# A change to a kernel

A Trainium2 kernel in raw Bass. Each change is traced through the code before it is run; then its result is given, and at the end why.

## The inputs

From the reference program:

~~~python
D_MODEL = 1024
BATCH = 1
SEQ = 256
DEPTH = 2
CHUNK = 64
N_META = 16
N_PAD = CHUNK - N_META
N_MIXERS = 2
RMS_EPS = 1e-6
L2_EPS = 1e-6
GDN_QK_HEADS = 8
GDN_V_HEADS = 16
GDN_HEAD_DIM = 128
GDN_CONV = 4
GDN_KEY_DIM = GDN_QK_HEADS * GDN_HEAD_DIM
GDN_VAL_DIM = GDN_V_HEADS * GDN_HEAD_DIM
GDN_QKV_DIM = 2 * GDN_KEY_DIM + GDN_VAL_DIM
GDN_IN = GDN_QKV_DIM + GDN_VAL_DIM + 2 * GDN_V_HEADS
ML_HEADS = 4
ML_QK_DIM = 128
ML_V_DIM = 256
ML_GATE_CAP = 15.0
ML_QK_TOT = ML_HEADS * ML_QK_DIM
ML_V_TOT = ML_HEADS * ML_V_DIM
ML_IN = 2 * ML_QK_TOT + 2 * ML_V_TOT + 2 * ML_HEADS
FFN_DIM = 2816
FFN_CONV = 3
N_GDN_LAYERS = (DEPTH + 1) // 2
N_ML_LAYERS = DEPTH // 2
DEPTH_2 = 1
MEM_LEN = 256
CHUNK_2 = 128
SG_GROUPS = 8
SG_GROUP_DIM = 64
SG_WIDTH = SG_GROUPS * SG_GROUP_DIM
MLA_HEADS = 8
MLA_NOPE = 64
MLA_ROPE = 32
MLA_V = 64
MLA_QK = MLA_NOPE + MLA_ROPE
MLA_Q_RANK = 384
MLA_KV_RANK = 256
MLA_WIDTH = MLA_HEADS * MLA_V
MEM_HEADS = 4
MEM_HEAD_DIM = 128
N_BRANCH = 3
def setup_inputs(seed=0):
    out = dict(first_inputs(seed))
    for name, value in second_inputs(seed + 1).items():
        if name != "x":
            out[name + "_2"] = value
    return out
def setup_inputs(seed=0):
    import zlib
    import numpy as np
    out = dict(_drawn_inputs(seed))
    spreads = {}
    factors = {'ffn_conv_b': 4.093,
     'ffn1_norm_2': 5.904,
     'mix_norm_2': 5.487,
     'b_gate_2': 8.0,
     'sg_ln_g_2': 22.352,
     'sg_ln_b_2': 47.763,
     'sg_b_2': 3.609,
     'mla_cq_norm_2': 8.0,
     'mla_ckv_norm_2': 8.0,
     'mla_q_norm_2': 8.0,
     'mla_k_norm_2': 8.0,
     'mem_norm_2': 8.0,
     'mem_q_norm_2': 8.0,
     'mem_k_norm_2': 8.0,
     'ffn2_norm_2': 6.057}
    for name, (base, spread) in spreads.items():
        noise = np.random.default_rng([zlib.crc32(name.encode()), seed]).standard_normal(out[name].shape)
        drawn = base * np.exp(spread * noise) if base else spread * noise
        out[name] = __import__('jax').numpy.asarray(drawn.astype(out[name].dtype))
    for name, factor in factors.items():
        out[name] = (out[name] * factor).astype(out[name].dtype)
    return out
~~~

## The kernel

This version passes the check below. Parts that the changes do not touch are left out, as marked.

~~~python
from contextlib import ExitStack
import numpy as np
import concourse.bass as bass
from concourse import mybir
F32 = mybir.dt.float32
F32R = mybir.dt.float32r
I32 = mybir.dt.int32
ALU = mybir.AluOpType
ACT = mybir.ActivationFunctionType
AX_X = mybir.AxisListType.X
P = 128
D = 1024
DB = D // P
SEQ = 256
META = 16
T = META + SEQ
TILES = [(0, META), (META, P), (META + P, P)]
HQ, HV = 8, 16
# ... lines 19 to 21 left out
MLA_H, NOPE, ROPE, QK = 8, 64, 32, 96
# ... lines 23 to 38 left out
MIXED = (T, T - LIVE)
FED = (T, SEQ)
# ... lines 41 to 61 left out
        self.name, self.slabs, self.parts, self.per_product, self.blocks, self.split = name, slabs, parts, per_product, blocks, split
        self.products = slabs * parts // per_product
        self.turn = SLOTS * per_product if parts < BANKS and per_product > 1 else SLOTS
def plan():
    out, slab, product, part = {}, 0, 0, 0
# ... lines 67 to 89 left out
    at = 0
    for name, n in sizes:
        table[name] = (at, n)
# ... lines 93 to 108 left out
    def sem(self, name):
        if name not in self.sems:
            self.sems[name] = self.make_sem(name)
        return self.sems[name]
    def begin(self, name):
        self.pos[name] = 0
    def inc(self, ins, name, step=None):
        self.pos[name] = self.pos.get(name, 0) + 1
        if step is not None:
            key = (name, step)
            assert self.seen.get(key, self.pos[name]) == self.pos[name], key
            self.seen[key] = self.pos[name]
        self.seen[name] = max(self.seen.get(name, 0), self.pos[name])
        return ins.then_inc(self.sem(name), 1)
    def value(self, name, step, turn=0):
        per = self.counts.get(name, 1)
        at = per if step == "last" else self.counts.get((name, step), 1)
# ... lines 126 to 128 left out
    def at(self, name, step="last", turn=0):
        return self.sem(name), self.value(name, step, turn)
    def own(self, eng, name, turn=0):
        n = self.pos.get(name, 0)
        if n > 0:
            eng.wait_ge(self.sem(name), n if isinstance(turn, int) and turn == 0 else turn * self.counts.get(name, 1) + n)
def program(nc, x_t, meta_t, mem_t, positions, stream, consts, params, sg_w_t, sg_bias, out_t, counts):
    with ExitStack() as ctx:
# ... lines 137 to 141 left out
        S = Steps(make_sem, counts)
# ... lines 143 to 145 left out
        with nc.sbuf_tensor("w_spare", [P, 2 * SPLIT_SLOTS * SLOT], F32) as t:
            spare = t
# ... lines 148 to 159 left out
        ps = [ctx.enter_context(nc.psum_tensor(f"bank{i}", [P, 512], F32))[:, :] for i in range(8)]
        def cn(name, lo=0, n=None):
            at, size = CONST_COLS[name]
            return Cn[:, at + lo:at + lo + (size if n is None else n)]
# ... lines 164 to 166 left out
        def area(at, *shape, of=None):
            n = int(np.prod(shape))
            v = (work if of is None else of)[:, at:at + n]
            if len(shape) == 2:
                v = v.rearrange("p (a b) -> p a b", b=shape[1])
            if len(shape) == 3:
                v = v.rearrange("p (a b c) -> p a b c", b=shape[1], c=shape[2])
            return v
        ident, ones = cn("ident"), cn("ones")
# ... lines 176 to 179 left out
        x_in = [S.sem(f"x_in{half}") for half in range(2)]
# ... lines 181 to 199 left out
        def split_slab(eng, which, s, ph=None, i=None):
# ... lines 201 to 204 left out
            if which == "hi":
# ... lines 206 to 208 left out
                eng.activation(w_hi[:, slot, 0:size], raw_w, ACT.Copy).then_inc(hi_done, 1)
            else:
                eng.wait_ge(hi_done, at(SLOTS, s + 1))
                eng.tensor_tensor(w_lo[:, slot, 0:size], raw_w, w_hi[:, slot, 0:size].bitcast(F32), ALU.subtract).then_inc(lo_done, 1)
# ... lines 213 to 217 left out
        def each_product(eng, name, size, body, table=None, turns=None, split=None, late=None, lag=0, between=None,
# ... lines 219 to 279 left out
        def stream_pe(pe, name, x, n, between=None, lead=0, after_block=None, after_lead=None):
            ph = PLAN[name]
            kb = ph.blocks // ph.parts
            def slab(j, i, looped):
# ... lines 284 to 341 left out
        A_HI, A_LO = (area(A_AT + i * DB * A_STEP, DB, A_STEP, of=work_r) for i in range(2))
        A2_HI, A2_LO = (area(A2_AT + i * DB * SEQ, DB, SEQ, of=work_r) for i in range(2))
        STEPS = 8
        def split_act(act, use, src, hi, blocks, n, ready=None):
# ... lines 346 to 352 left out
        def split_dve(dve, use, src, hi, lo, blocks, n):
            S.begin("x_lo")
            per = blocks // STEPS
            for i in range(STEPS):
                k = slice(per * i, per * i + per)
                dve.wait_ge(*S.at("x_hi", i, use))
                S.inc(dve.tensor_tensor(lo[:, k, 0:n], src[:, k, 0:n], hi[:, k, 0:n].bitcast(F32), ALU.subtract), "x_lo", i)
        def split_input(pe, hi, lo, n, arrive=None):
# ... lines 361 to 367 left out
        def by_step(pe, use, per=1):
            return lambda k: pe.wait_ge(*S.at("x_lo", k // per, use)) if k % per == 0 else None
# ... lines 370 to 379 left out
        def norm_act(act, use, src, blocks, n, width, ready=None, kind="norm", table=True):
# ... lines 381 to 387 left out
            act.wait_ge(*S.at(f"{kind}_pe", "sums", use))
# ... lines 389 to 391 left out
        def square_sums_pool(pool, turn, kind, use, n):
            S.begin("square_sums")
            for k in range(1, DB - 1):
                pool.wait_ge(*S.at(f"{kind}_act", f"sq{k}", use))
# ... lines 396 to 398 left out
        def norm_pooled_pe(pe, turn, kind, use, n):
# ... lines 400 to 402 left out
            pe.wait_ge(*S.at(f"{kind}_act", f"sq{DB - 1}", use))
            S.inc(pe.matmul(stat[kind][:, 0:n], ones, sq[:, DB - 1, 0:n], start=False, stop=True), f"{kind}_pe", "sums")
        def norm_pe(pe, use, blocks, n, kind="norm"):
            S.begin(f"{kind}_pe")
            for k in range(blocks):
                pe.wait_ge(*S.at(f"{kind}_act", f"sq{k}", use))
                mm = pe.matmul(stat[kind][:, 0:n], ones, sq[:, sq_at[kind] + k, 0:n], start=(k == 0), stop=(k == blocks - 1))
            S.inc(mm, f"{kind}_pe", "sums")
        def input_sum_pe(pe, use, k, n=SEQ):
            pe.wait_ge(*S.at("pre_act", f"sq{k}", use))
# ... lines 413 to 416 left out
        def norm_dve(dve, use, n, src, gain, dst, blocks, add=None, kind="norm", after=None):
            S.begin(f"{kind}_dve")
            dve.wait_ge(*S.at(f"{kind}_act", "rms", use))
            S.inc(dve.reciprocal(rms_of[kind][:, 0, 0:n], rms_of[kind][:, 1, 0:n]), f"{kind}_dve", "rstd")
            dve.wait_ge(*S.at(f"{kind}_dve", "rstd", use))
            if add is not None:
                S.begin("norm_add")
            for k in range(blocks + (1 if after is None else 2)):
# ... lines 425 to 427 left out
                if add is not None and 1 <= k <= blocks:
                    dve.wait_ge(*S.at(f"{kind}_dve", f"k{k - 1}", use))
# ... lines 430 to 432 left out
        rrow = sb("rrow", [HV, 2, T])
        def rown_squares(act, squares):
            for src, dst in squares:
                act.activation(dst, src, ACT.Square).then_inc(S.sem("rown_squares"), 1)
        def rown_act(act, use, squares, n, rows, scale, eps, table=True):
            S.begin("rown_act")
            rown_squares(act, squares)
            if table:
                act.preload_act_table(ACT.Sqrt)
            act.wait_ge(*S.at("rown_pe", "sums", use))
            if use:
                act.wait_ge(*S.at("rown_dve", "rows", use - 1))
            S.inc(act.activation(rrow[0:rows, 1, 0:n], ps[5 if use == 3 else 4][0:rows, 0:n], ACT.Sqrt, bias=eps[0:rows, :], scale=scale), "rown_act", "root")
        def rown_dve(dve, use, n, rows):
            S.begin("rown_dve")
            dve.wait_ge(*S.at("rown_act", "root", use))
            S.inc(dve.reciprocal(rrow[0:rows, 0, 0:n], rrow[0:rows, 1, 0:n]), "rown_dve", "rows")
        def rown_pe(pe, use, sqr, blocks, per_row, n, rows):
            S.begin("rown_pe")
# ... lines 452 to 458 stand in the diff
                mm = pe.matmul(ps[5 if use == 3 else 4][0:rows, 0:n], cn("row_of", 15 - h, rows)[0:src.shape[0], :], src,
                               start=(k == 0), stop=(k == blocks - 1))
            S.inc(mm, "rown_pe", "sums")
        qkv = area(0, 32, T)
        raw_c = area(8704, 4, T + 3)
        conv_y = area(8704 + 4 * (T + 3), 4, T)
# ... lines 465 to 471 stand in the diff
        qn = area(8704 + 4352, 2, T)
        kn = area(8704 + 4896, 2, T)
        qd = area(8704 + 5440, 4, T)
# ... lines 475 to 479 left out
        sqw = sq[:, :, :].rearrange("p a b -> p (a b)")
        names = ["vb", "nkbe", "ktl", "A0T", "attn", "X", "XT", "Am"]
        def tile4(v):
            return v.rearrange("p (a b) -> p a b", b=P)
        buf = {2: {n: area(par0 + 512 * i, 4, P) for i, n in enumerate(names)},
# ... lines 485 to 498 stand in the diff
        hid_hi, hid_lo = (area(i * FB * T, FB, T, of=work_r) for i in range(2))
        hid1_hi, hid1_lo = (area(i * FB * SEQ, FB, SEQ, of=work_r) for i in range(2))
        f_at = 2 * FB * T
# ... lines 502 to 517 left out
        scr_o = nc.dram_tensor("rows_scratch_o", (HV, T), F32, kind="Internal").ap()
# ... lines 519 to 529 left out
        def rows_act(act):
# ... lines 531 to 539 left out
            act.wait_ge(*S.at("rows_dve", "diff"))
# ... lines 541 to 564 left out
        def rows_pe(pe):
            pe.wait_ge(*S.at("rows_dve", "rows"))
            for c, (t0, n) in enumerate(TILES):
                for q, r in enumerate((R_BETA, R_G, R_EGL, R_NBEG)):
                    mm = pe.transpose(PSB[0:n, (c * 4 + q) * HV:(c * 4 + q + 1) * HV], row[r][:, t0:t0 + n], ident[0:HV, 0:HV])
            S.inc(mm, "rows_pe")
        def cols_dve(dve):
            dve.wait_ge(*S.at("rows_pe"))
            for c, (t0, n) in enumerate(TILES):
                src = PSB[0:n, c * 64:c * 64 + 64].rearrange("p (a b) -> p a b", b=HV)
                S.inc(dve.tensor_copy(colv[0:n, c, :, :], src[:, 0:3, :]), "cols_dve")
                S.inc(dve.tensor_copy(colb[0:n, c, :], src[:, 3, :]), "cols_dve")
        CONV_AHEAD = 4
        at, n = PARAM_COLS["gdn_conv"]
        gdn_taps = Pm[:, at:at + n].rearrange("p (b t) -> p b t", t=4)
        def qkv_act(act):
            def project(un):
                act.wait_ge(*S.at("qkv_dve", turn=un.u))
                act.wait_ge(*S.at("qkv_act", turn=un.u))
                un.ready(act)
                act.activation(raw_c[:, un.j % 4, 3:T + 3], un.bank()[:, 0:T], ACT.Copy)
                un.free(act.activation(conv_y[:, un.j % 4, :], un.bank()[:, 0:T], ACT.Copy, scale=gdn_taps[:, un.u, 3:4]))
            def silu(un):
# ... lines 588 to 594 stand in the diff
                un.was_read(dve)
                y, r = conv_y[:, un.j % 4, :], raw_c[:, un.j % 4, :]
                for t in (0, 1, 2):
# ... lines 598 to 604 stand in the diff
            return ps[4 * (c % 2) + i]
        def two(v):
            return v.unsqueeze(2).broadcast_to([v.shape[0], v.shape[1], 2, v.shape[-1]])
        def by2(v):
            return v.rearrange("p (a b) n -> p a b n", b=2)
        def over(v, n):
            return v.unsqueeze(1).broadcast_to([v.shape[0], n, v.shape[-1]])
        def down(v, n):
            return v.unsqueeze(2).broadcast_to([v.shape[0], v.shape[1], n])
        def first_pool(pool):
            inc = lambda ins, step=None: S.inc(ins, "first_pool", step)
            pool.wait_ge(*S.at("rows_dve", "rows"))
# ... lines 617 to 630 stand in the diff
                    pool.wait_ge(*S.at("first_dve", "XT0"))
# ... lines 632 to 677 stand in the diff
                act.wait_ge(*S.at("first_pe", f"Y{l}"))
                inc(act.activation(c0["Y"], ps[7][0:META, 0:256].rearrange("p (a b) -> p a b", b=META), ACT.Copy), f"Y{l}")
# ... lines 680 to 690 stand in the diff
            pe.wait_ge(*S.at("first_dve", "kn"))
            for h in range(HQ):
# ... lines 693 to 703 stand in the diff
            inc(mm, "X")
            for l in range(1, L0):
                pe.wait_ge(*S.at("first_pool", f"Am{l}"))
                if l == 1:
                    pe.wait_ge(*S.at("first_act", "X"))
                pe.wait_ge(*S.at("first_dve", f"XT{l - 1}"))
# ... lines 710 to 734 stand in the diff
        def fetch_norm_rows(pool, t):
            pool.dma_start(bc[:, 0:4, :].rearrange("p (a b) t -> p a b t", b=2),
                           on_all(scratch, t * (2 * T), (8 * T, 2), (T, 2), (1, T))).then_inc(S.sem("bc_in"), 16)
        def ahead_kn(dve, t):
            S.begin("ahead_dve")
            dve.wait_ge(S.sem("bc_in"), t * 32 + 32)
            qk = work[:, 0:16 * T].rearrange("p (s g h t) -> p s g h t", s=2, h=2, t=T)
            S.inc(dve.tensor_tensor(qn, qk[:, 0, t, :, :], bc[:, 0:2, :], ALU.mult), "ahead_dve")
            S.inc(dve.tensor_tensor(kn, qk[:, 1, t, :, :], bc[:, 2:4, :], ALU.mult), "ahead_dve", "kn")
        def ahead_diff(dve, t):
            for c in (1, 2):
                t0, n = TILES[c]
                S.inc(dve.tensor_tensor(buf[c]["dec"], bc[:, 8:12, t0:t0 + n], over(cn("causal")[:, 0:P], 4), ALU.add), "ahead_dve")
            for c in (1, 2):
                S.own(dve, "ahead_dve", t)
                g_col = colv[:, c, 1, :].rearrange("p (g h) -> p g h", h=4)[:, t, :]
                S.inc(dve.tensor_tensor(buf[c]["dec"], buf[c]["dec"], down(g_col, P), ALU.subtract), "ahead_dve", f"diff{c}")
# ... lines 752 to 755 left out
        def ahead_exp(act, t):
            for c in (1, 2):
                act.wait_ge(*S.at("ahead_dve", f"diff{c}", t))
                S.inc(act.activation(buf[c]["dec"], buf[c]["dec"], ACT.Exp), "ahead_act", f"dec{c}")
        def ahead_beta(pool, t):
            S.begin("ahead_pool")
            for c in (1, 2):
                t0, n = TILES[c]
                pool.wait_ge(*S.at("ahead_act", f"dec{c}", t))
                S.inc(pool.tensor_tensor(buf[c]["decb"], buf[c]["dec"], bc[:, 4:8, t0:t0 + n], ALU.mult), "ahead_pool", f"decb{c}")
# ... lines 766 to 787 left out
        def group_dve(dve, g, last):
# ... lines 789 to 793 left out
            half = lambda v, i: tile4(v)[:, 2 * i:2 * i + 2, :]
            for c in CHUNKS:
                B = buf[c]
                dve.wait_ge(*S.at("scan_pe", f"kk{c}", g))
                dve.wait_ge(*S.at("ahead_pool", f"decb{c}", g))
# ... lines 799 to 803 left out
            def attn(c):
                B = buf[c]
                inc(dve.tensor_tensor(by2(B["attn"]), two(half(bank(c, 3), 0)), by2(B["dec"]), ALU.mult))
            def keys(c, name, scale):
                inc(dve.tensor_tensor(by2(buf[c][name]), two(half(bank(c, 3), 1)), by2(down(scale, P)), ALU.mult), f"{name}{c}")
# ... lines 809 to 835 left out
            inc(dve.tensor_tensor(St2, St2, tile4(bank(1, 3)), ALU.add), "S")
        def group_act(act, g, last):
# ... lines 838 to 840 left out
            for c in CHUNKS:
                B = buf[c]
                act.wait_ge(*S.at("scan_pe", f"tok{c}", g))
# ... lines 844 to 875 left out
        def group_pe(pe, g):
# ... lines 877 to 880 left out
            pe.wait_ge(*S.at("ahead_dve", "kn", g))
# ... lines 882 to 942 left out
            for c in CHUNKS:
# ... lines 944 to 948 left out
                for h in H4:
                    pe.matmul(bank(c, 1)[:, col(h)], B["XT"][:, h, :], B["vb"][:, h, :], start=True, stop=False)
# ... lines 951 to 953 left out
                if c == 1:
                    for h in H4:
                        mm = pe.matmul(bank(c, 3)[:, col(h)], B["ktl"][:, h, :], B["X"][:, h, :], start=True, stop=True)
                    inc(mm, "S")
                pe.wait_ge(*S.at("scan_pool", "qd", g))
                for h in H4:
                    pe.matmul(bank(c, 2)[:, col(h)], state[:, h, :], qd[:, h, t0:t0 + n], start=True, stop=False)
                    mm = pe.matmul(bank(c, 2)[:, col(h)], B["X"][:, h, :], B["attn"][:, h, :], start=False, stop=True)
                inc(mm, f"o{c}")
        GROUPS = 4
        def scan_pool(pool):
            first_pool(pool)
            ahead_beta(pool, 0)
            with pool.Fori(0, GROUPS - 1) as g:
                group_pool(pool, g, False)
# ... lines 969 to 976 stand in the diff
        def scan_act(act):
# ... lines 978 to 991 stand in the diff
        def scan_done(eng):
            eng.wait_ge(S.sem("group_out"), GROUPS + 1)
            eng.wait_ge(*S.at("scan_dve", "S", GROUPS - 1))
            eng.wait_ge(*S.at("scan_pool", turn=GROUPS - 1))
        def gate_pool(pool):
            pool.wait_ge(*S.at("rown_dve", "rows", 1))
            pool.dma_start(scr_o, rrow[:, 0, :]).then_inc(S.sem("o_rows_out"), 16)
            pool.wait_ge(S.sem("o_rows_out"), 16)
            pool.dma_start(obc, on_all(scr_o, 0, (T, HV), (1, T))).then_inc(S.sem("o_rows_in"), 16)
        def gate_act(act):
            def body(un):
                un.ready(act)
                act.wait_ge(*S.at("gate_dve", turn=un.u))
                un.free(act.activation(zs[:, un.j % 4, :], un.bank()[:, 0:T], ACT.Silu))
            each_product(act, "gdn_z", 1, body, ACT.Silu, split="hi")
        def gate_dve(dve):
            def body(un):
                S.begin("gate_dve")
                dve.wait_ge(S.sem("o_rows_in"), 16)
                o = qkv[:, 16 + un.u, :]
# ... lines 1012 to 1017 left out
        def evac_mix_act(act, name, n):
            def body(un):
# ... lines 1020 to 1032 left out
        def conv_up_act(act, layer):
            taps, bias = ffn_params(layer)
            w = FED[layer]
            def project(un):
# ... lines 1037 to 1043 left out
            def silu(un):
# ... lines 1045 to 1049 left out
        def conv_up_dve(dve, layer):
            taps, bias = ffn_params(layer)
            n, w, at = MIXED[layer], FED[layer], (2, 0)[layer]
            def body(un):
# ... lines 1054 to 1059 left out
            def late(un):
# ... lines 1061 to 1072 left out
        def conv_up_pool(pool, layer):
            w, hi, lo = FED[layer], (hid_hi, hid1_hi)[layer], (hid_lo, hid1_lo)[layer]
            def body(un):
# ... lines 1076 to 1156 left out
        def ml_in_act(act):
            def body(un):
# ... lines 1159 to 1161 left out
            def between(slab):
# ... lines 1163 to 1174 left out
        def ml_in_dve(dve):
            def body(un):
                un.ready(dve)
                un.free(dve.tensor_tensor(mlT[:, un.u, :], un.bank()[:, 0:T], rs[:, 0, 0:T], ALU.mult))
            def between(slab):
# ... lines 1180 to 1213 left out
        def ml_pe(pe):
# ... lines 1215 to 1231 left out
            def sums(h):
# ... lines 1233 to 1252 left out
        def ml_act(act):
# ... lines 1254 to 1256 left out
            def squares(h):
                act.wait_ge(*S.at("ml_pe", f"num{h}"))
                if h >= 2:
                    act.wait_ge(*S.at("ml_pe", f"sums{h - 2}"))
# ... lines 1261 to 1266 left out
            def root(h):
                act.wait_ge(*S.at("ml_pe", f"sums{h}"))
# ... lines 1269 to 1373 left out
        def up_act(act, name):
            def body(un):
# ... lines 1376 to 1379 left out
        def up_dve(dve, name):
            turn = lambda un: un.u + (FB if name == "up3" else 0)
            def body(un):
# ... lines 1383 to 1387 left out
            def late(un):
# ... lines 1389 to 1393 left out
        def up_pool2(pool, name):
            def body(un):
# ... lines 1396 to 1412 left out
        def input_dve(dve, k, use, gain_of, n=SEQ):
# ... lines 1414 to 1416 left out
            dve.wait_ge(*S.at("x_hi", k, use))
            S.inc(dve.scalar_tensor_tensor(out=lo[:, k, 0:n], in0=src[:, k, 0:n], scalar=gain_of(k), in1=hi[:, k, 0:n].bitcast(F32),
                                           op0=ALU.mult, op1=ALU.subtract), "x_lo", k)
        def input_scale_dve(dve, use, n=SEQ):
            S.begin("pre_dve")
            dve.wait_ge(*S.at("pre_act", "rms", use))
# ... lines 1423 to 1431 left out
        def down_dve(dve, name, late=None):
# ... lines 1433 to 1469 left out
                un.ready(dve), un.free(dve.tensor_tensor(dst(un.j), un.bank()[:, 0:SEQ], scale2, ALU.mult))), turns=0, split="lo")
        def uv_act(act):
            def body(un):
# ... lines 1473 to 1476 left out
        def sg_pool(pool):
            pool.dma_start(Wsg, sg_w_t).then_inc(S.sem("sg_in"), 16)
            for half in range(2):
                pool.dma_start(sg_bt[64 * half:64 * half + 64, :, :],
                               bass.AP(sg_bias.tensor, half * P, [[0, 64], [2 * P, 4], [1, P]])).then_inc(S.sem("sg_in"), 16)
# ... lines 1482 to 1517 left out
        def sg_tok_act(act):
            for c in range(2):
                act.wait_ge(*S.at("sg_pe", f"tok{c}"))
# ... lines 1521 to 1601 left out
        def rot_pe(pe, i):
            if i == 0:
                pe.wait_ge(*S.at("mla_act", "q"))
                pe.wait_ge(*S.at("rown_act", "root", 2))
# ... lines 1606 to 1629 left out
        def mla_k_dve(dve):
            dve.wait_ge(*S.at("rown_act", "root", 2))
# ... lines 1632 to 1657 left out
        def mla_pool(pool):
            pool.wait_ge(*S.at("rown_dve", "rows", 3))
# ... lines 1660 to 1673 left out
        def mem_rows_pool(pool):
            pool.wait_ge(*S.at("rown_dve", "rows", 2))
# ... lines 1676 to 1686 left out
        def scores_pe(pe, h):
            causal, rows, part, q, k, v, _ = head(h)
# ... lines 1689 to 1698 left out
        def turn_pe(pe, h):
            causal, rows, part, q, k, v, _ = head(h)
# ... lines 1701 to 1721 left out
        def softmax_dve(dve, h):
            causal, rows, part, q, k, v, _ = head(h)
# ... lines 1724 to 1743 left out
        def exp_act(act, h):
            causal, rows, part, q, k, v, _ = head(h)
# ... lines 1746 to 1762 left out
        def gates_pe(pe, x):
            def between(j):
# ... lines 1765 to 1776 left out
        def gates_act(act):
            def between(j):
# ... lines 1779 to 1801 left out
        def gates_dve(dve):
            def between(j):
# ... lines 1804 to 1820 left out
        def branches_dve(dve):
            def body(un):
# ... lines 1823 to 1850 left out
        normed = lambda eng, use: (lambda k: eng.wait_ge(*S.at("norm_dve", f"k{k}", use)))
        @block.sync
        def _(sp):
            for half in range(2):
                rows = slice(half * D // 2, (half + 1) * D // 2)
                sp.dma_start(hs[:, half * DB // 2:(half + 1) * DB // 2, META:T],
                             x_t[rows, :].rearrange("(k p) t -> p k t", p=P)).then_inc(x_in[half], 16)
# ... lines 1858 to 1896 left out
        def _(act):
            act.wait_ge(S.sem("meta_in"), 16)
            act.wait_ge(S.sem("group_out"), 1)
            norm_act(act, 0, H1, 8, T, D, ready=lambda k: act.wait_ge(x_in[k // (DB // 2)], 16))
            split_act(act, 0, a, A_HI, 8, T, ready=normed(act, 0))
            prepare(act, "hi", "gdn_qkv")
# ... lines 1903 to 1909 stand in the diff
            prepare(act, "hi", "gdn_z")
            split_act(act, 1, a, A_HI, 8, T)
            rown_act(act, 1, [], T, 16, 1.0 / P, cn("eps"))
            gate_act(act)
            split_act(act, 2, qkv[:, 16:32, :], O_HI, 16, T, ready=lambda k: act.wait_ge(*S.at("gate_dve", turn=k + 4)))
            evac_mix_act(act, "gdn_out", T)
            for layer in range(2):
                if layer:
# ... lines 1918 to 1920 left out
                    norm_act(act, 1, None, 8, T, D, kind="pre", table=False)
# ... lines 1922 to 1924 left out
                norm_act(act, 1 + 2 * layer, None, 8, MIXED[layer], D, table=False)
# ... lines 1926 to 1985 left out
        def _(dve):
            for i in range(BANKS):
                dve.memset(rs[:, 0, 4 * i:4 * i + 4], 0.0).then_inc(bank_free[i], 1)
            dve.memset(raw_c[:, :, 0:3], 0.0).then_inc(S.sem("qkv_dve"), CONV_AHEAD * 3)
            dve.memset(rs[:, 0, 16:20], 0.0).then_inc(S.sem("qkv_act"), CONV_AHEAD)
# ... lines 1991 to 1999 left out
            dve.wait_ge(S.sem("qkv_act"), CONV_AHEAD)
# ... lines 2001 to 2008 left out
            for half in range(2):
                dve.wait_ge(x_in[half], 16)
            dve.wait_ge(S.sem("meta_in"), 16)
            norm_dve(dve, 0, T, H1, gain("norm_w", 0), A1, 8)
            split_dve(dve, 0, a, A_HI, A_LO, 8, T)
# ... lines 2014 to 2022 stand in the diff
            rown_dve(dve, 1, T, 16)
            gate_dve(dve)
            split_dve(dve, 2, qkv[:, 16:32, :], O_HI, O_LO, 16, T)
            each_product(dve, "gdn_out", 1, nothing, turns=0, split="lo", end="hold")
            for layer in range(2):
                if layer:
# ... lines 2029 to 2032 left out
                    each_product(dve, "ml_out", 1, nothing, turns=0, split="lo", end="hold")
# ... lines 2034 to 2038 left out
                norm_dve(dve, 1 + 2 * layer, MIXED[layer], mixed, gain("norm_w", (4 * layer + 1) * DB), mixed, 8,
                         add=(2 * layer, lambda k: hs[:, k, T - MIXED[layer]:T]),
# ... lines 2041 to 2048 left out
                norm_dve(dve, 2 + 2 * layer, FED[layer], fed, gain("norm_w", (4 * layer + 3) * DB), fed, 8,
                         add=(2 * layer + 1, lambda k: hs[:, k, T - FED[layer]:T]),
# ... lines 2051 to 2092 left out
        def _(pe):
            from_a = lambda m, k: a[:, k, :]
            a_parts = lambda use, n: split_input(pe, A_HI, A_LO, n, by_step(pe, use))
            a2_parts = lambda use: split_input(pe, A2_HI, A2_LO, SEQ, by_step(pe, use))
# ... lines 2097 to 2104 left out
                if k == DB - 1:
                    mm.then_inc(product_done, 1)
                pe.wait_ge(*S.at("x_lo", k, 4))
            pe.wait_ge(S.sem("small_in"), 32)
# ... lines 2109 to 2117 stand in the diff
            stream_pe(pe, "gdn_z", a_parts(1, T), T)
            stream_pe(pe, "gdn_out", split_input(pe, O_HI, O_LO, T, by_step(pe, 2, per=2)), T)
            for layer in range(2):
                if layer:
                    stream_pe(pe, "ml_in", split_input(pe, A_HI, A_LO, T, gates_block), T, lead=1, after_block=lambda k: input_sum_pe(pe, 1, k, T),
                              between=lambda slab: ml_in_pe(pe, slab))
                    ml_pe(pe)
                    stream_pe(pe, "ml_out", split_input(pe, ML_HI, ML_LO, MIXED[1], by_step(pe, 5)), MIXED[1], lead=1)
                n = MIXED[layer]
                norm_pooled_pe(pe, 2 * layer, "norm", 1 + 2 * layer, n)
                stream_pe(pe, f"up{layer}", a_parts(3 + 3 * layer, n), n, lead=1, after_block=lambda k: input_sum_pe(pe, 2 * layer, k, n))
                hidden = hidden_input(pe, (hid_hi, hid1_hi)[layer], (hid_lo, hid1_lo)[layer], FED[layer], "up_pool", FB * layer + 2)
                stream_pe(pe, f"down{layer}", hidden, FED[layer])
                norm_pooled_pe(pe, 2 * layer + 1, "norm", 2 + 2 * layer, FED[layer])
            stream_pe(pe, "up2", a2_parts(7), SEQ, lead=1, after_block=lambda k: input_sum_pe(pe, 3, k))
            mem_norm_pe(pe)
            stream_pe(pe, "down2", hidden_input(pe, hid2_hi, hid2_lo, SEQ, "hid_pool", 4), SEQ)
            in_x = a2_parts(8)
            stream_pe(pe, "in_uv", in_x, SEQ, lead=1, after_lead=lambda: norm_pooled_pe(pe, 4, "pre", 4, SEQ))
            stream_pe(pe, "in_cq_kr", in_x, SEQ, between=lambda j: sg_mean_pe(pe) if j == 1 else None)
# ... lines 2138 to 2179 left out
def stream_layout(w):
# ... lines 2181 to 2190 left out
        for at, src in places:
# ... lines 2192 to 2198 left out
    qkv = 2 * HQ * P + HV * P
# ... lines 2200 to 2233 left out
def const_layout():
# ... lines 2235 to 2237 left out
        at, n = CONST_COLS[name]
# ... lines 2239 to 2252 left out
    half = ROPE // 2
# ... lines 2254 to 2258 left out
    row_of = np.zeros((P, 31))
# ... lines 2260 to 2273 left out
        at, n = PARAM_COLS[name]
# ... lines 2275 to 2320 left out
~~~

## The check

Each version is built for the chip and then run in the instruction-level simulator with its race detector on. The run must end, and the outputs must be finite and agree with the reference within bounds. A version can fail by a data race, a semaphore race, a deadlock, NaN or inf, wrong values, a read of memory that it has not written, or a refusal by the build. The simulator fills memory that was never written with NaN and refuses most reads of bytes that still belong to an earlier tile. The race detector takes semaphore waits and drains, with what follows from them, as order. Queue order serves between TensorE's matmuls and transposes, except in the row-tile case below; on another engine it does not order a compute instruction's write after an earlier compute instruction's read, whatever the distance. It also counts as data races, when nothing orders them, two engines on one PSUM bank and 32-partition quadrant, reads included; two matmuls from different row tiles of one tiling mode into one bank and quadrant; and two Pool instructions in which different Q7 cores both read or both write the same 16 partitions, the cores being counted from each operand's start partition. A wait on an engine's compute instruction covers its earlier compute instructions. Most reads of SBUF or PSUM bytes last written under another tensor's name are refused, padding included.

## Change 1, to the kernel above

~~~diff
--- before.py
+++ after.py
@@ -452,7 +452,7 @@
             if use == 3:
                 pe.wait_ge(*S.at("mla_act", "ksq"))
             else:
-                pe.wait_ge(S.sem("rown_squares"), (1, 2, 4)[use])
+                pe.wait_ge(S.sem("rown_squares"), (16, 17, 19)[use])
             for k in range(blocks):
                 src = sqr(k)
                 h = k // per_row
@@ -465,7 +465,7 @@
         rows_at = 8704 + 8 * T + 12
         R_BETA, R_G, R_EG, R_EGL, R_NBEG, R_X, R_Y, R_A, R_Z = range(9)
         row = [work[0:HV, rows_at + i * T:rows_at + (i + 1) * T] for i in range(9)]
-        sqh = area(rows_at + 9 * T, 16, T)
+        sqh = area(8704 + 16 * T, 16, T)
         colv = sb("colv", [P, 3, 3, HV])
         colb = sb("colb", [P, 3, HV])
         bc = area(8704, 16, T)
@@ -485,14 +485,14 @@
                1: {n: tile4(mixw[:, 512 * i:512 * (i + 1)]) if i < 4 else tile4(sqw[:, 512 * (i - 4):512 * (i - 3)])
                    for i, n in enumerate(names)}}
         St0 = area(0, HV, P, of=spare)
-        bc0 = area(2048, 64, META, of=spare)
+        bc0 = sqw[:, 0:64 * META].rearrange("p (a b) -> p a b", b=META)
         for i, n in enumerate(("Y", "decb", "dec")):
             for c in (1, 2):
                 buf[c][n] = area(3072 + 1024 * i + 512 * (c - 1), 4, P, of=spare)
         vb0, ktl0 = (area(par0 + 2048 * i, HV, P) for i in range(2))
         c0 = {n: mixw[0:META, 256 * i:256 * (i + 1)].rearrange("p (a b) -> p a b", b=META)
               for i, n in enumerate(("dec", "decb", "A0T", "attn", "X", "XT", "Am", "Y"))}
-        kn0, qn0 = (spare[:, 6144 + 128 * i:6144 + 128 * (i + 1)].rearrange("p (a b) -> p a b", b=META) for i in range(2))
+        kn0, qn0 = (sqw[:, 1024 + 128 * i:1024 + 128 * (i + 1)].rearrange("p (a b) -> p a b", b=META) for i in range(2))
         obc = area(8704, HV, T)
         osq = area(8704 + 16 * T, HV, T)
         zs = sqw[:, 0:4 * T].rearrange("p (a b) -> p a b", b=T)
@@ -588,7 +588,15 @@
                 S.begin("qkv_act")
                 act.wait_ge(*S.at("qkv_dve", turn=un.u + CONV_AHEAD))
                 S.inc(act.activation(qkv[:, un.u, :], conv_y[:, un.j % 4, :], ACT.Silu), "qkv_act", "silu")
-            each_product(act, "gdn_qkv", 1, project, ACT.Silu, split="hi", late=silu, lag=2)
+                if 1 <= un.u <= 16:
+                    act.wait_ge(*S.at("qkv_act", turn=un.u - 1 + CONV_AHEAD))
+                    rown_squares(act, [(qkv[:, un.u - 1, :], sqh[:, un.u - 1, :])])
+            def beside(slab):
+                if slab == 6:
+                    first_decay_act(act)
+                elif slab == 12:
+                    rown_act(act, 0, [], T, 16, cn("l2_scale")[0:16, :], cn("l2_eps"), table=False)
+            each_product(act, "gdn_qkv", 1, project, split="hi", late=silu, lag=2, between=beside)
         def qkv_dve(dve):
             def body(un):
                 S.begin("qkv_dve")
@@ -598,7 +606,28 @@
                     S.own(dve, "qkv_dve", un.u + CONV_AHEAD)
                     S.inc(dve.scalar_tensor_tensor(out=y, in0=r[:, t:t + T], scalar=gdn_taps[:, un.u, t:t + 1], in1=y,
                                                    op0=ALU.mult, op1=ALU.add), "qkv_dve")
-            each_product(dve, "gdn_qkv", 1, body, split="lo")
+            def beside(slab):
+                if slab == 4:
+                    cols_dve(dve)
+                elif slab == 5:
+                    S.own(dve, "cols_dve")
+                    first_diff_dve(dve)
+                elif slab == 7:
+                    first_decay_dve(dve)
+                elif slab == 13:
+                    rown_dve(dve, 0, T, 16)
+                elif slab == 15:
+                    first_keys_dve(dve)
+            each_product(dve, "gdn_qkv", 1, body, split="lo", between=beside)
+        def qkv_pe(pe, slab):
+            if slab == 3:
+                rows_pe(pe)
+            for k in (2 * slab - 8, 2 * slab - 7) if 4 <= slab < 12 else ():
+                pe.wait_ge(S.sem("rown_squares"), k + 1)
+                mm = pe.matmul(ps[4][0:16, 0:T], cn("row_of", 15 - k, 16), sqh[:, k, :], start=(k == 0), stop=(k == 15))
+                if k == 15:
+                    S.begin("rown_pe")
+                    S.inc(mm, "rown_pe", "sums")
         L0, L1 = 4, 7
         lvl = cn("level").rearrange("p (l b) -> p l b", b=P)
         def bank(c, i):
@@ -617,14 +646,14 @@
             for q, src in ((1, row[R_BETA]), (2, row[R_G]), (3, row[R_EG])):
                 pool.dma_start(scratch[16 * q:16 * q + 16, :], src).then_inc(S.sem("scan_rows_out"), 16)
             pool.wait_ge(S.sem("scan_rows_out"), 48)
-            pool.wait_ge(*S.at("cols_dve"))
-            pool.wait_ge(*S.at("qkv_act", turn=31 + CONV_AHEAD))
             pool.dma_start(bc0[:, 16:64, :], on_all(scratch, 16 * T, (T, 48), (1, META))).then_inc(S.sem("first_rows_in"), 16)
-            fetch_gate_rows(pool, 0)
             pool.wait_ge(*S.at("rown_dve", "rows", 0))
             pool.dma_start(scratch[0:16, :], rrow[:, 0, :]).then_inc(S.sem("scan_rows_out"), 16)
             pool.wait_ge(S.sem("scan_rows_out"), 64)
             pool.dma_start(bc0[:, 0:16, :], on_all(scratch, 0, (T, 16), (1, META))).then_inc(S.sem("first_rows_in"), 16)
+            pool.wait_ge(*S.at("cols_dve"))
+            pool.wait_ge(*S.at("qkv_act", turn=31 + CONV_AHEAD))
+            fetch_gate_rows(pool, 0)
             fetch_norm_rows(pool, 0)
             for l in range(1, L0):
                 if l == 1:
@@ -632,46 +661,61 @@
                 else:
                     pool.wait_ge(*S.at("first_pe", f"Y{l - 1}"))
                 inc(pool.tensor_tensor(c0["Am"], c0["A0T"], over(lvl[0:META, l, 0:META], HV), ALU.mult), f"Am{l}")
+        def first_diff_dve(dve):
+            dve.wait_ge(S.sem("first_rows_in"), 16)
+            S.inc(dve.tensor_tensor(c0["dec"], bc0[0:META, 32:48, :], over(cn("causal")[0:META, 0:META], HV), ALU.add), "first_dve")
+            S.own(dve, "first_dve")
+            S.inc(dve.tensor_tensor(c0["dec"], c0["dec"], down(colv[0:META, 0, 1, :], META), ALU.subtract), "first_dve", "diff")
+        def first_decay_dve(dve):
+            dve.wait_ge(*S.at("first_act", "dec"))
+            S.inc(dve.tensor_tensor(c0["decb"], c0["dec"], bc0[0:META, 16:32, :], ALU.mult), "first_dve", "decb")
+        def first_keys_dve(dve):
+            dve.wait_ge(S.sem("first_rows_in"), 32)
+            for u in (7, 15):
+                dve.wait_ge(*S.at("qkv_act", turn=u + CONV_AHEAD))
+            S.inc(dve.tensor_tensor(kn0, qkv[:, 8:16, 0:META], bc0[:, 8:16, :], ALU.mult), "first_dve")
+            S.inc(dve.tensor_tensor(qn0, qkv[:, 0:8, 0:META], bc0[:, 0:8, :], ALU.mult), "first_dve", "kn")
         def first_dve(dve):
             inc = lambda ins, step=None: S.inc(ins, "first_dve", step)
             own = lambda: S.own(dve, "first_dve")
-            dve.wait_ge(S.sem("first_rows_in"), 32)
-            inc(dve.tensor_tensor(kn0, qkv[:, 8:16, 0:META], bc0[:, 8:16, :], ALU.mult))
-            inc(dve.tensor_tensor(qn0, qkv[:, 0:8, 0:META], bc0[:, 0:8, :], ALU.mult), "kn")
-            inc(dve.tensor_tensor(c0["dec"], bc0[0:META, 32:48, :], over(cn("causal")[0:META, 0:META], HV), ALU.add))
-            own()
-            inc(dve.tensor_tensor(c0["dec"], c0["dec"], down(colv[0:META, 0, 1, :], META), ALU.subtract), "diff")
-            dve.wait_ge(*S.at("first_act", "dec"))
-            inc(dve.tensor_tensor(c0["decb"], c0["dec"], bc0[0:META, 16:32, :], ALU.mult))
             own()
             dve.wait_ge(*S.at("first_pe", "kq"))
             kk, kq = (ps[6][0:META, 128 * i:128 * (i + 1)].rearrange("p (a b) -> p a b", b=META) for i in range(2))
             inc(dve.tensor_tensor(by2(c0["A0T"]), two(kk), by2(c0["decb"]), ALU.mult))
-            inc(dve.tensor_tensor(by2(c0["attn"]), two(kq), by2(c0["dec"]), ALU.mult), "attn")
             own()
             inc(dve.tensor_tensor(c0["Y"], c0["A0T"], over(lvl[0:META, 0, 0:META], HV), ALU.mult))
             own()
             inc(dve.tensor_tensor(c0["XT"], over(ident[0:META, 0:META], HV), c0["Y"], ALU.subtract), "XT0")
-            dve.wait_ge(*S.at("first_pe", "tok"))
-            for b in range(2):
-                kt = two(tile4(ps[b][0:META, :]))
-                inc(dve.tensor_tensor(by2(ktl0[0:META, 8 * b:8 * b + 8, :]), kt, by2(down(colv[0:META, 0, 2, 8 * b:8 * b + 8], P)), ALU.mult))
-            for b in range(4):
-                inc(dve.tensor_tensor(vb0[0:META, 4 * b:4 * b + 4, :], tile4(ps[2 + b][0:META, :]), down(colv[0:META, 0, 0, 4 * b:4 * b + 4], P),
-                                      ALU.mult), "vb" if b == 3 else None)
+            inc(dve.tensor_tensor(by2(c0["attn"]), two(kq), by2(c0["dec"]), ALU.mult), "attn")
+            def values(half):
+                dve.wait_ge(*S.at("first_pe", f"vtok{half}"))
+                for b in (2 * half, 2 * half + 1):
+                    inc(dve.tensor_tensor(vb0[0:META, 4 * b:4 * b + 4, :], tile4(ps[2 + b][0:META, :]),
+                                          down(colv[0:META, 0, 0, 4 * b:4 * b + 4], P), ALU.mult), "vb" if b == 3 else None)
             for l in range(1, L0):
                 if l < L0 - 1:
                     dve.wait_ge(*S.at("first_pe", f"XX{l}"))
                     inc(dve.tensor_tensor(c0["X"], c0["X"], ps[7][0:META, 256:512].rearrange("p (a b) -> p a b", b=META), ALU.subtract))
                 dve.wait_ge(*S.at("first_pe", f"XXT{l}"))
                 inc(dve.tensor_tensor(c0["XT"], c0["XT"], ps[6][0:META, 256:512].rearrange("p (a b) -> p a b", b=META), ALU.subtract), f"XT{l}")
+                if l == 1:
+                    for b in range(2):
+                        kt = two(tile4(ps[b][0:META, :]))
+                        inc(dve.tensor_tensor(by2(ktl0[0:META, 8 * b:8 * b + 8, :]), kt, by2(down(colv[0:META, 0, 2, 8 * b:8 * b + 8], P)), ALU.mult),
+                            "ktl" if b else None)
+                    values(0)
+                elif l == 2:
+                    values(1)
+            ahead_kn(dve, 0)
+            ahead_diff(dve, 0)
             dve.wait_ge(*S.at("first_pe", "S"))
             for b in range(2):
                 inc(dve.tensor_copy(St0[:, 4 * b:4 * b + 4, :], tile4(ps[b])), "S" if b else None)
+        def first_decay_act(act):
+            act.wait_ge(*S.at("first_dve", "diff"))
+            S.inc(act.activation(c0["dec"], c0["dec"], ACT.Exp), "first_act", "dec")
         def first_act(act):
             inc = lambda ins, step=None: S.inc(ins, "first_act", step)
-            act.wait_ge(*S.at("first_dve", "diff"))
-            inc(act.activation(c0["dec"], c0["dec"], ACT.Exp), "dec")
             act.wait_ge(*S.at("first_pe", "X"))
             inc(act.activation(c0["X"], ps[7][0:META, 256:512].rearrange("p (a b) -> p a b", b=META), ACT.Copy), "X")
             for l in range(1, L0):
@@ -680,11 +724,12 @@
             act.wait_ge(*S.at("first_pe", "vn"))
             for b in range(4):
                 inc(act.activation(vb0[0:META, 4 * b:4 * b + 4, :], tile4(ps[2 + b][0:META, :]), ACT.Copy), "vn" if b == 3 else None)
-            act.wait_ge(*S.at("first_pe", "o"))
-            inc(act.activation(qkv[:, 16:32, 0:META], ps[6][:, 0:256].rearrange("p (a b) -> p a b", b=META), ACT.Copy))
+            ahead_exp(act, 0)
             act.wait_ge(*S.at("first_pe", "S"))
             for b in (2, 3):
                 inc(act.activation(St0[:, 4 * b:4 * b + 4, :], tile4(ps[b]), ACT.Copy), "S" if b == 3 else None)
+            act.wait_ge(*S.at("first_pe", "o"))
+            inc(act.activation(qkv[:, 16:32, 0:META], ps[6][:, 0:256].rearrange("p (a b) -> p a b", b=META), ACT.Copy), "o")
         def first_pe(pe):
             inc = lambda ins, step=None: S.inc(ins, "first_pe", step)
             small = lambda b, half, h: ps[b][0:META, 256 * half + h * META:256 * half + (h + 1) * META]
@@ -693,11 +738,15 @@
                 pe.matmul(small(6, 0, h), kn0[:, h, :], kn0[:, h, :], start=True, stop=True)
                 mm = pe.matmul(small(6, 0, 8 + h), kn0[:, h, :], qn0[:, h, :], start=True, stop=True)
             inc(mm, "kq")
-            for h in range(HQ):
-                pe.transpose(ps[h // 4][0:META, h % 4 * P:(h % 4 + 1) * P], kn0[:, h, :], ident)
-            for h in range(HV):
-                mm = pe.transpose(ps[2 + h // 4][0:META, h % 4 * P:(h % 4 + 1) * P], qkv[:, 16 + h, 0:META], ident)
-            inc(mm, "tok")
+            def keys():
+                pe.wait_ge(*S.at("qkv_act", turn=31 + CONV_AHEAD))
+                for h in range(HQ):
+                    mm = pe.transpose(ps[h // 4][0:META, h % 4 * P:(h % 4 + 1) * P], kn0[:, h, :], ident)
+                inc(mm, "ktok")
+            def values(half):
+                for h in range(8 * half, 8 * half + 8):
+                    mm = pe.transpose(ps[2 + h // 4][0:META, h % 4 * P:(h % 4 + 1) * P], qkv[:, 16 + h, 0:META], ident)
+                inc(mm, f"vtok{half}")
             pe.wait_ge(*S.at("first_dve", "XT0"))
             for h in range(HV):
                 mm = pe.transpose(small(7, 1, h), c0["XT"][:, h, :], ident[0:META, 0:META])
@@ -710,25 +759,33 @@
                 for h in range(HV):
                     mm = pe.matmul(small(7, 0, h), c0["Am"][:, h, :], c0["X"][:, h, :], start=True, stop=True)
                 inc(mm, f"Y{l}")
+                if l == 1:
+                    keys()
+                elif l == 2:
+                    values(1)
                 pe.wait_ge(*S.at("first_act", f"Y{l}"))
                 if l < L0 - 1:
                     for h in range(HV):
                         mm = pe.matmul(small(7, 1, h), c0["XT"][:, h, :], c0["Y"][:, h, :], start=True, stop=True)
                     inc(mm, f"XX{l}")
+                if l == 1:
+                    pe.wait_ge(*S.at("first_dve", "attn"))
                 for h in range(HV):
                     mm = pe.matmul(small(6, 1, h), c0["Y"][:, h, :], c0["XT"][:, h, :], start=True, stop=True)
                 inc(mm, f"XXT{l}")
+                if l == 1:
+                    values(0)
             pe.wait_ge(*S.at("first_dve", f"XT{L0 - 1}"))
             for h in range(HV):
                 mm = pe.matmul(ps[2 + h // 4][0:META, h % 4 * P:(h % 4 + 1) * P], c0["XT"][:, h, :], vb0[0:META, h, :], start=True, stop=True)
             inc(mm, "vn")
             pe.wait_ge(*S.at("first_act", "vn"))
             for h in range(HV):
+                mm = pe.matmul(ps[h // 4][:, h % 4 * P:(h % 4 + 1) * P], ktl0[0:META, h, :], vb0[0:META, h, :], start=True, stop=True)
+            inc(mm, "S")
+            for h in range(HV):
                 mm = pe.matmul(ps[6][:, h * META:(h + 1) * META], vb0[0:META, h, :], c0["attn"][:, h, :], start=True, stop=True)
             inc(mm, "o")
-            for h in range(HV):
-                mm = pe.matmul(ps[h // 4][:, h % 4 * P:(h % 4 + 1) * P], ktl0[0:META, h, :], vb0[0:META, h, :], start=True, stop=True)
-            inc(mm, "S")
         def fetch_gate_rows(pool, t):
             pool.dma_start(bc[:, 4:16, :].rearrange("p (a b) t -> p a b t", b=4),
                            on_all(scratch, t * (4 * T) + 16 * T, (16 * T, 3), (T, 4), (1, T))).then_inc(S.sem("bc_in"), 16)
@@ -969,8 +1026,6 @@
             group_pool(pool, GROUPS - 1, True)
         def scan_dve(dve):
             first_dve(dve)
-            ahead_kn(dve, 0)
-            ahead_diff(dve, 0)
             with dve.Fori(0, GROUPS - 1) as g:
                 group_dve(dve, g, False)
             group_dve(dve, GROUPS - 1, True)
@@ -978,14 +1033,13 @@
             act.preload_act_table(ACT.Exp)
             ahead_v(act, 0)
             first_act(act)
-            ahead_exp(act, 0)
             with act.Fori(0, GROUPS - 1) as g:
                 group_act(act, g, False)
             group_act(act, GROUPS - 1, True)
         def scan_pe(pe):
             first_pe(pe)
             pe.wait_ge(*S.at("first_dve", "S"))
-            pe.wait_ge(*S.at("first_act", "S"))
+            pe.wait_ge(*S.at("first_act", "o"))
             with pe.Fori(0, GROUPS - 1) as g:
                 group_pe(pe, g)
             group_pe(pe, GROUPS - 1)
@@ -1903,7 +1957,6 @@
             rows_act(act)
             qkv_act(act)
             act.wait_ge(*S.at("qkv_act", turn=31 + CONV_AHEAD))
-            rown_act(act, 0, [(qkv[:, 0:16, :], sqh)], T, 16, cn("l2_scale")[0:16, :], cn("l2_eps"))
             scan_act(act)
             scan_done(act)
             rown_squares(act, [(qkv[:, 16:32, :], osq)])
@@ -2014,9 +2067,6 @@
             prepare(dve, "lo", "gdn_qkv")
             rows_dve(dve)
             qkv_dve(dve)
-            cols_dve(dve)
-            rown_dve(dve, 0, T, 16)
-            S.own(dve, "cols_dve")
             scan_dve(dve)
             prepare(dve, "lo", "gdn_z")
             split_dve(dve, 1, a, A_HI, A_LO, 8, T)
@@ -2109,9 +2159,7 @@
             norm_pe(pe, 0, 8, T)
             pe.wait_ge(*S.at("norm_dve", "k7", 0))
             stream_pe(pe, "gdn_ba", from_a, T)
-            stream_pe(pe, "gdn_qkv", a_parts(0, T), T)
-            rows_pe(pe)
-            rown_pe(pe, 0, lambda k: sqh[:, k, :], 16, 1, T, 16)
+            stream_pe(pe, "gdn_qkv", a_parts(0, T), T, between=lambda slab: qkv_pe(pe, slab))
             scan_pe(pe)
             pe.wait_ge(S.sem("group_out"), GROUPS + 1)
             rown_pe(pe, 1, lambda k: osq[:, k, :], 16, 1, T, 16)
~~~

### Trace

1. The hunks in order.
 - `rown_pe` thresholds on `rown_squares` go from (1, 2, 4) to (16, 17, 19).
 - `sqh` moves from `rows_at + 9T` to `8704 + 16T` in `work`.
 - `bc0`, `kn0` and `qn0` leave `spare` for `sqw[0:1024]` and `sqw[1024:1280]`.
 - `qkv_act` squares q/k blocks one by one and gains `beside` at slabs 6 and 12. `qkv_dve` gains slabs 4, 5, 7, 13 and 15. New `qkv_pe` does `rows_pe` at slab 3 and sums into `ps[4]` at slabs 4 to 11.
 - `first_pool` waits for `cols_dve` and silu 31 later.
 - `first_dve`, `first_act` and `first_pe` are split and reordered. `ktok`, `vtok0`, `vtok1`, `ktl` and `first_act` step `o` are new, and S comes before o.
 - `ahead_kn`, `ahead_diff` and `ahead_exp` move inside the first chunk. `scan_pe` waits for `o`. The old calls go.

2. Square counts. `if 1 <= un.u <= 16` squares block `u-1`: u=1 gives block 0, u=8 block 7, u=16 block 15. That is 16 increments. `osq` makes 17 and the two-square call makes 19, so the thresholds agree. Each square waits `qkv_act` turn `u-1+4`. With one silu increment per turn and the 4 initial increments, u=1 waits for 5, exactly silu 0's increment. On the PE, k waits for `k + 1`, also exact.

3. Bytes of `sqh`. T=272, so `sqh` is 13056..17408. The rows start at 8704+2176+12=10892; row 7 is 12796..13068 and row 8 ends at 13340. Does square 0 overwrite live rows? It hits the end of `R_A` and most of `R_Z`. PE reads rows 0, 1, 3, 4 and the pool DMAs read 1-named `R_BETA`, `R_G`, `R_EG`; neither touches rows 7 or 8. DVE uses in `rows_dve` precede `qkv_dve`, whose completion `silu` waits for, and ACT uses in `rows_act` are covered by ACT's own wait on silu. That overlap is ordered. `conv_y` ends at 10892 and `bc` at 13056, so neither meets `sqh`. `A_AT` is left out; A_HI and A_LO are still being read then, and no printed line shows a clash. The new end, 17408, lies below the old one, 17692.

4. `sqw`. Could norm 0 still be reading `sq` when the `bc0` DMA lands? Pool waits `rows_dve` "rows", downstream of `gdn_ba`, which PE issues after `norm_pe`, so those reads are complete. Of `buf[1]`, `attn` and `X` cover `sqw[0:1024]` and `XT` covers 1024:1536. Those are group writes, and `scan_pe` starts only after `first_dve` S and `first_act` o, both downstream of every `kn0` and `bc0` reader. The name is the same tensor `sq`, so no foreign-name read arises.

5. One semaphore, two DMAs: can `dve.wait_ge(S.sem("first_rows_in"), 16)` be met by the second DMA's increments? The second `bc0` DMA is issued after `rown_dve` rows 0, which DVE issues at slab 13, after passing this wait at slab 5. The second cannot begin until the wait has passed. `bc_in` is only waited at 32, both fetches, and `scan_rows_out` at 48 and then 64, with the fourth DMA issued after the 48.

6. Is there a cycle during the stream? With 32 blocks in 16 slabs, two units each:
 - PE slab 3 issues `rows_pe`; DVE slab 4 reads it; DVE slab 5 needs the first DMA, which needs only the rows.
 - ACT slab 6 needs DVE slab 5; DVE slab 7 needs ACT slab 6.
 - PE slab 4 wants squares 0 and 1, made after about unit 4, slab 2. PE slab 11 wants square 15, made with lag 2 after unit 18, slab 9.
 - ACT slab 12 needs PE slab 11; DVE slab 13 needs ACT slab 12; DVE slab 15 needs the second DMA, which needs slab 13 and silus 7 and 15.
 
 Every edge points backward in slab number. The pool's wait for silu 31 now stands after the second `bc0` DMA, which is what keeps slab 15 from waiting on itself. The slab grouping and whether `between` unrolls `un.u` into an integer are in left-out lines; `ml_in` already uses `between(slab)`.

7. PSUM during the stream. `rs[:, 0, 4*i:4*i+4]` for BANKS followed by `16:20` fits at most four rotating banks. The old `rows_pe` wrote `PSB` straight after the stream with no wait on ACT's bank reads, so `PSB` cannot be a streaming bank. It is not `ps[4]` either: the old `rown_pe` was unordered with `cols_dve`. The exact bank mapping is left out; nothing printed puts a stream product in bank 4.

8. First-chunk banks, by hand.
 - `kq` in bank 6 follows `kn`. XT0 transposes to bank 7; ACT reads X, and PE waits `first_act` X before Y1.
 - l=1: Y1, then `keys()` waits silu 31 and writes banks 0, 1. XX1 follows ACT's Y1 read. XXT1 into bank 6 would collide with DVE's late read of `kq` for `attn`; `pe.wait_ge(*S.at("first_dve", "attn"))` closes it. `values(0)` writes banks 2, 3 while DVE reads 0, 1. DVE has no explicit `ktok` wait, but it waits XXT1, later on PE.
 - l=2: `values(1)` writes banks 4, 5; bank 4's ACT root read precedes `kn`. XX2 and XXT2 follow XT1.
 - l=3: XT3 follows all `ktl0` and `vb0` writes, so `vn` into banks 2..5 is free of readers.
 - S into 0..3 follows ACT's `vn` reads; o into bank 6 follows XT3. DVE reads 0, 1 and ACT reads 2, 3 then 6: distinct banks.

9. Same-engine DVE dependencies. `first_diff_dve` has `own` between its two ops and `S.own(dve, "cols_dve")` before. `A0T` follows `own()`, covering `decb`. XT0 to XT1 passes through PE and back. `attn` reads `dec`, waited for in `first_decay_dve`.

10. Early `ahead` work. `ahead_kn` writes 13056..14144, the first `sqh` rows; PE's sums precede XXT3, which DVE has waited for. `vb0` and `ktl0` share the `par0` region of `buf[2]`, which must coexist with `qn` and `kn` in the groups. `dec` sits at `spare` 5120..6144, away from `St0` 0..2048, and PE's split reads are over. Both bc fetches are issued before Pool's `Am` levels, so `bc_in` 32 does not wait on DVE's `XT0`. `ahead_exp` needs only `diff`, and Pool's `ahead_beta` only that. Group Pool may now start before S; its body is left out, and PE products it needs start after S and o.

11. `scan_pe` now waits for `o`, ACT's last increment, which covers S too. Removing `ACT.Silu` preload affects speed: by the Trainium skill's ScalarE page the back end puts a load before an activation that needs one.

12. Weighing. No printed line gives a fault. The riskiest new access is XXT1 into bank 6 beside DVE's delayed `attn` read, closed by the wait on `attn`; the next is `sqh` over rows 7 and 8, closed by the silu waits. Residual risk lies in the unseen bank map, `A_AT` and Pool's group body. The forecast is a pass.

Verdict before the run: it passes the check (chance of passing: 77 in 100).

### Result

The version passed the check. It also gave the right result on a Trainium2 chip.

## Why change 1 passed

A near version failed with a data race:

~~~text
PsumBankConflict: PSUM bank conflict (core 0): PE WRITE(bank6) and the earlier DVE READ(bank6) both use PSUM bank 6, partitions 0-31, and nothing orders them: the earlier instruction is DVE instruction #170 and engine PE is only synchronized with DVE instructions through #169.
Prior Instruction I-4350 : DVE TensorTensor out=[dt.float32@mix_set+768:[[2176, 16], [1, 256]]] in=[dt.float32@bank6_set+128:[[512, 16], [16, 8], [0, 2], [1, 16]], dt.float32@mix_set:[[2176, 16], [1, 256]]] op=AluOpType.mult  update:S[first_dve]++1
[cut]
~~~

From that version to this one:

~~~diff
--- before.py
+++ after.py
@@ -769,4 +769,6 @@
                         mm = pe.matmul(small(7, 1, h), c0["XT"][:, h, :], c0["Y"][:, h, :], start=True, stop=True)
                     inc(mm, f"XX{l}")
+                if l == 1:
+                    pe.wait_ge(*S.at("first_dve", "attn"))
                 for h in range(HV):
                     mm = pe.matmul(small(6, 1, h), c0["Y"][:, h, :], c0["XT"][:, h, :], start=True, stop=True)
~~~

The change moves the `attn` product in `first_dve` from before `Y` and `XT0` to after `XT0`. In the old order the wait of `first_pe` on `XT0` also covered `attn`, because a wait on an engine's compute instruction covers its earlier compute instructions. In the new order `attn` is the instruction after `XT0`, and that wait no longer reaches it.

The product reads `kq` from bank 6. XXT1, written through `small(6, 1, h)`, goes to the same bank. Its columns 256 to 511 are disjoint from the 128 to 255 that `attn` reads, yet the check counts two engines on one bank and quadrant as a race. The PE's other waits at l=1 (`Am1`, `first_act` `X` and `Y1`) follow `XT0` and do not cover `attn`. `keys()` waits for a silu, which does not either.

The line that holds it is `pe.wait_ge(*S.at("first_dve", "attn"))` under `if l == 1`. The near version lacks only that. Its message names DVE #170, writing `mix_set+768` (`c0["attn"]`, 3·256) from `bank6_set+128`, with PE synchronized only through #169. The rule is in the check's text, and the PSUM page of the Trainium skill states the same collision for the chip.

The trace in hindsight. Step 8 decided it: XXT1 "would collide with DVE's late read of `kq`", closed by the `attn` wait, which is the line the near version lacks.

One step is false. Step 5 says "`bc_in` is only waited at 32"; `ahead_kn` waits `t * 32 + 32`, which is 32 at t=0 and 64 at t=1. The step's conclusion for the first chunk stands.

Steps 3, 6, 7 and 10 rested partly on left-out lines: `A_AT`, the slab plan, the bank map with `PSB`, the split buffers in `spare`, and the Pool group body. The pass settles these doubts for the simulated run, and the chip gave the right result.

To carry over. When a PSUM read is moved after the instruction whose step the next writer waits on, check that some wait of that writer still covers the read, by bank and quadrant and not by column.
